# Gate-table stores moved from the scalar queue to the sync queue in quarters, with the block schedule and expert-row sums re-spaced

A Trainium2 kernel in raw Bass, reviewed for correctness before it was run.

## The reference

~~~python
import math
import jax, jax.numpy as jnp
from jax import lax
import numpy as np
D_MODEL = 1024
BATCH = 1
SEQ = 512
DEPTH = 1
DEC_BATCH = 8
DEC_SEQ = 8
PAST_LEN = 4096
PAGE_SIZE = 128
N_META = 16
NORM_EPS = 1e-6
CONV_A_DIM = D_MODEL
CONV_A_W = 3
SSD_INNER = 2 * D_MODEL
SSD_HEADDIM = 64
SSD_HEADS = SSD_INNER // SSD_HEADDIM
SSD_STATE = 128
SSD_GROUPS = 4
SSD_HPG = SSD_HEADS // SSD_GROUPS
SSD_CONV_W = 4
SSD_CONV_DIM = SSD_INNER + 2 * SSD_GROUPS * SSD_STATE
SSD_CHUNK = 128
IN_DIM = 3 * CONV_A_DIM + SSD_INNER + SSD_CONV_DIM + SSD_HEADS + 2 * D_MODEL
PEER_HEADS = 8
N_KEYS = 128
N_EXPERTS = N_KEYS * N_KEYS
PEER_TOPK = 16
PEER_QDIM = 256
PEER_HALF = PEER_QDIM // 2
PEER_BLOCK = 256
kernel_name = 'hybrid_shortconv_ssd_peer_step'
def rmsnorm(x, w):
    xf = x.astype(jnp.float32)
    inv = lax.rsqrt(jnp.mean(xf * xf, axis=-1, keepdims=True) + NORM_EPS)
    return (xf * inv).astype(x.dtype) * w.astype(x.dtype)
def causal_dwconv(x_padded, w):
    c = x_padded.shape[-1]
    return lax.conv_general_dilated(
        x_padded, w.astype(x_padded.dtype)[:, None, :], window_strides=(1,), padding='VALID',
        dimension_numbers=('NWC', 'WIO', 'NWC'), feature_group_count=c)
def split_in_proj(proj):
    sizes = (CONV_A_DIM, CONV_A_DIM, CONV_A_DIM, SSD_INNER, SSD_CONV_DIM, SSD_HEADS, D_MODEL, D_MODEL)
    points = np.cumsum(np.array(sizes))[:-1].tolist()
    return jnp.split(proj, points, axis=-1)
def ssd_chunked(x, dt, a, bm, cm, state0, chunk):
    b, L = x.shape[0], x.shape[1]
    nc = L // chunk
    x = x.reshape(b, nc, chunk, SSD_GROUPS, SSD_HPG, SSD_HEADDIM)
    dt = dt.reshape(b, nc, chunk, SSD_GROUPS, SSD_HPG)
    bm = bm.reshape(b, nc, chunk, SSD_GROUPS, SSD_STATE)
    cm = cm.reshape(b, nc, chunk, SSD_GROUPS, SSD_STATE)
    cum = jnp.cumsum(dt * a, axis=2)
    causal = jnp.tril(jnp.ones((chunk, chunk), dtype=bool))[:, :, None, None]
    seg = cum[:, :, :, None] - cum[:, :, None, :]
    decay = jnp.exp(jnp.where(causal, seg, -jnp.inf))
    cb = jnp.einsum('bcqgn,bckgn->bcqkg', cm, bm)
    w_qk = cb[..., None] * decay * dt[:, :, None]
    y_diag = jnp.einsum('bcqkgh,bckghp->bcqghp', w_qk, x)
    decay_end = jnp.exp(cum[:, :, -1:] - cum)
    chunk_states = jnp.einsum('bckgn,bckgh,bckghp->bcghpn', bm, decay_end * dt, x)
    chunk_decay = jnp.exp(cum[:, :, -1])
    def step(s, inp):
        d, cs = inp
        return d[..., None, None] * s + cs, s
    final, prev = lax.scan(step, state0, (jnp.moveaxis(chunk_decay, 1, 0), jnp.moveaxis(chunk_states, 1, 0)))
    prev = jnp.moveaxis(prev, 0, 1)
    y_off = jnp.einsum('bcqgn,bcghpn,bcqgh->bcqghp', cm, prev, jnp.exp(cum))
    y = (y_diag + y_off).reshape(b, L, SSD_GROUPS, SSD_HPG, SSD_HEADDIM)
    return y, final
def token_mixers(h, conv_a_prev, conv_ssd_prev, ssm_prev, segments,
                 w_in, conv_a_w, w_a_out, ssd_conv_w, ssd_conv_b, ssd_dt_bias, ssd_a_log,
                 ssd_d, ssd_norm_w, w_ssd_out, w_o):
    b, L, _ = h.shape
    dty = h.dtype
    a_b, a_c, a_x, z, xbc, dt_raw, g_a, g_b = split_in_proj(h @ w_in)
    u = a_c * a_x
    u_full = jnp.concatenate([conv_a_prev.astype(dty), u], axis=1)
    br_a = (a_b * causal_dwconv(u_full, conv_a_w)) @ w_a_out
    new_conv_a = u_full[:, u_full.shape[1] - (CONV_A_W - 1):]
    xbc_full = jnp.concatenate([conv_ssd_prev.astype(dty), xbc], axis=1)
    xbc_c = jax.nn.silu(causal_dwconv(xbc_full, ssd_conv_w) + ssd_conv_b.astype(dty))
    new_conv_ssd = xbc_full[:, xbc_full.shape[1] - (SSD_CONV_W - 1):]
    xs, bm, cm = jnp.split(xbc_c, [SSD_INNER, SSD_INNER + SSD_GROUPS * SSD_STATE], axis=-1)
    xh = xs.astype(jnp.float32).reshape(b, L, SSD_GROUPS, SSD_HPG, SSD_HEADDIM)
    bm = bm.astype(jnp.float32).reshape(b, L, SSD_GROUPS, SSD_STATE)
    cm = cm.astype(jnp.float32).reshape(b, L, SSD_GROUPS, SSD_STATE)
    dt = jax.nn.softplus(dt_raw.astype(jnp.float32) + ssd_dt_bias.astype(jnp.float32))
    dt = dt.reshape(b, L, SSD_GROUPS, SSD_HPG)
    a = -jnp.exp(ssd_a_log.astype(jnp.float32)).reshape(SSD_GROUPS, SSD_HPG)
    state = ssm_prev.astype(jnp.float32).reshape(b, SSD_GROUPS, SSD_HPG, SSD_HEADDIM, SSD_STATE)
    ys = []
    start = 0
    for length, chunk in segments:
        y_seg, state = ssd_chunked(xh[:, start:start + length], dt[:, start:start + length], a,
                                   bm[:, start:start + length], cm[:, start:start + length], state, chunk)
        ys.append(y_seg)
        start += length
    y = jnp.concatenate(ys, axis=1) + ssd_d.astype(jnp.float32).reshape(SSD_GROUPS, SSD_HPG, 1) * xh
    gated = (y.reshape(b, L, SSD_INNER) * jax.nn.silu(z.astype(jnp.float32))).reshape(b, L, SSD_GROUPS, -1)
    gated = gated * lax.rsqrt(jnp.mean(gated * gated, axis=-1, keepdims=True) + NORM_EPS)
    yn = gated.reshape(b, L, SSD_INNER).astype(dty) * ssd_norm_w.astype(dty)
    br_b = yn @ w_ssd_out
    merged = jax.nn.sigmoid(g_a) * br_a + jax.nn.sigmoid(g_b) * br_b
    new_ssm = state.reshape(b, SSD_HEADS, SSD_HEADDIM, SSD_STATE).astype(ssm_prev.dtype)
    return merged @ w_o, new_conv_a, new_conv_ssd, new_ssm
def peer(h, w_q, sub_keys, u_tab, v_tab):
    b, L, d = h.shape
    t = h.reshape(-1, d)
    n_tok = t.shape[0]
    n_blk = -(-n_tok // PEER_BLOCK)
    tp = jnp.pad(t, ((0, n_blk * PEER_BLOCK - n_tok), (0, 0))).reshape(n_blk, PEER_BLOCK, d)
    def block(tb):
        q = (tb @ w_q).reshape(PEER_BLOCK, PEER_HEADS, 2, PEER_HALF)
        s = jnp.einsum('thik,hink->thin', q, sub_keys.astype(q.dtype)).astype(jnp.float32)
        s_top, i_top = lax.top_k(s, PEER_TOPK)
        cand = (s_top[:, :, 0, :, None] + s_top[:, :, 1, None, :]).reshape(PEER_BLOCK, PEER_HEADS, PEER_TOPK * PEER_TOPK)
        best_s, best_c = lax.top_k(cand, PEER_TOPK)
        i1 = jnp.take_along_axis(i_top[:, :, 0], best_c // PEER_TOPK, axis=-1)
        i2 = jnp.take_along_axis(i_top[:, :, 1], best_c % PEER_TOPK, axis=-1)
        eid = i1 * N_KEYS + i2
        g = jax.nn.softmax(best_s, axis=-1)
        act = jax.nn.gelu(jnp.einsum('thkd,td->thk', u_tab[eid], tb).astype(jnp.float32), approximate=False)
        return jnp.einsum('thk,thkd->td', (g * act).astype(tb.dtype), v_tab[eid])
    out = lax.map(block, tp).reshape(-1, d)[:n_tok]
    return out.reshape(b, L, d)
def layer(x, conv_a_prev, conv_ssd_prev, ssm_prev, segments, lw):
    (norm_mix_w, w_in, conv_a_w, w_a_out, ssd_conv_w, ssd_conv_b, ssd_dt_bias, ssd_a_log, ssd_d,
     ssd_norm_w, w_ssd_out, w_o, norm_ffn_w, peer_w_q, peer_sub_keys, peer_u, peer_v) = lw
    mix, ca, cs, ss = token_mixers(rmsnorm(x, norm_mix_w), conv_a_prev, conv_ssd_prev, ssm_prev, segments,
                                   w_in, conv_a_w, w_a_out, ssd_conv_w, ssd_conv_b, ssd_dt_bias,
                                   ssd_a_log, ssd_d, ssd_norm_w, w_ssd_out, w_o)
    x = x + mix
    x = x + peer(rmsnorm(x, norm_ffn_w), peer_w_q, peer_sub_keys, peer_u, peer_v)
    return x, ca, cs, ss
def setup_inputs(seed: int = 0) -> dict:
    key = jax.random.key(seed)
    ks = jax.random.split(key, 32)
    f32 = jnp.float32
    nrm = lambda k, shape, scale: jax.random.normal(k, shape, f32) * scale
    dt_init = jnp.exp(jax.random.uniform(ks[10], (DEPTH, SSD_HEADS), f32, math.log(1e-3), math.log(1e-1)))
    return {
        'x_prompt': nrm(ks[0], (BATCH, SEQ, D_MODEL), 1.0),
        'x_sample': nrm(ks[1], (DEC_BATCH, DEC_SEQ, D_MODEL), 1.0),
        'state_conv_a': nrm(ks[2], (DEPTH, DEC_BATCH, CONV_A_W - 1, CONV_A_DIM), 1.0),
        'state_conv_ssd': nrm(ks[3], (DEPTH, DEC_BATCH, SSD_CONV_W - 1, SSD_CONV_DIM), 1.0),
        'state_ssm': nrm(ks[4], (DEPTH, DEC_BATCH, SSD_HEADS, SSD_HEADDIM, SSD_STATE), 0.1),
        'meta_tokens': nrm(ks[5], (N_META, D_MODEL), 1.0),
        'norm_mix_w': 1.0 + nrm(ks[6], (DEPTH, D_MODEL), 0.02),
        'w_in': nrm(ks[7], (DEPTH, D_MODEL, IN_DIM), D_MODEL ** -0.5),
        'conv_a_w': nrm(ks[8], (DEPTH, CONV_A_W, CONV_A_DIM), CONV_A_W ** -0.5),
        'w_a_out': nrm(ks[9], (DEPTH, CONV_A_DIM, D_MODEL), CONV_A_DIM ** -0.5),
        'ssd_conv_w': nrm(ks[11], (DEPTH, SSD_CONV_W, SSD_CONV_DIM), SSD_CONV_W ** -0.5),
        'ssd_conv_b': nrm(ks[12], (DEPTH, SSD_CONV_DIM), 0.01),
        'ssd_dt_bias': dt_init + jnp.log(-jnp.expm1(-dt_init)),
        'ssd_a_log': jnp.log(jax.random.uniform(ks[13], (DEPTH, SSD_HEADS), f32, 1.0, 16.0)),
        'ssd_d': 1.0 + nrm(ks[14], (DEPTH, SSD_HEADS), 0.1),
        'ssd_norm_w': 1.0 + nrm(ks[15], (DEPTH, SSD_INNER), 0.02),
        'w_ssd_out': nrm(ks[16], (DEPTH, SSD_INNER, D_MODEL), SSD_INNER ** -0.5),
        'w_o': nrm(ks[17], (DEPTH, D_MODEL, D_MODEL), D_MODEL ** -0.5),
        'norm_ffn_w': 1.0 + nrm(ks[18], (DEPTH, D_MODEL), 0.02),
        'peer_w_q': nrm(ks[19], (DEPTH, D_MODEL, PEER_HEADS * PEER_QDIM), D_MODEL ** -0.5),
        'peer_sub_keys': nrm(ks[20], (DEPTH, PEER_HEADS, 2, N_KEYS, PEER_HALF), PEER_HALF ** -0.5),
        'peer_u': nrm(ks[21], (DEPTH, N_EXPERTS, D_MODEL), D_MODEL ** -0.5),
        'peer_v': nrm(ks[22], (DEPTH, N_EXPERTS, D_MODEL), PEER_HEADS ** -0.5),
        'norm_final_w': 1.0 + nrm(ks[23], (D_MODEL,), 0.02),
    }
def reference(x_prompt, x_sample, state_conv_a, state_conv_ssd, state_ssm, meta_tokens,
              norm_mix_w, w_in, conv_a_w, w_a_out, ssd_conv_w, ssd_conv_b, ssd_dt_bias, ssd_a_log,
              ssd_d, ssd_norm_w, w_ssd_out, w_o, norm_ffn_w, peer_w_q, peer_sub_keys, peer_u, peer_v,
              norm_final_w):
    bp, s_len = x_prompt.shape[0], x_prompt.shape[1]
    bs, ds_len = x_sample.shape[0], x_sample.shape[1]
    dty = x_prompt.dtype
    meta = jnp.broadcast_to(meta_tokens.astype(dty)[None], (bp, N_META, D_MODEL))
    xp = jnp.concatenate([meta, x_prompt], axis=1)
    xs = x_sample
    seg_prompt = ((N_META, N_META), (s_len, SSD_CHUNK))
    seg_sample = ((ds_len, ds_len),)
    ca_p, cs_p, ss_p, ca_s, cs_s, ss_s = [], [], [], [], [], []
    for l in range(DEPTH):
        lw = (norm_mix_w[l], w_in[l], conv_a_w[l], w_a_out[l], ssd_conv_w[l], ssd_conv_b[l],
              ssd_dt_bias[l], ssd_a_log[l], ssd_d[l], ssd_norm_w[l], w_ssd_out[l], w_o[l],
              norm_ffn_w[l], peer_w_q[l], peer_sub_keys[l], peer_u[l], peer_v[l])
        zero_ca = jnp.zeros((bp, CONV_A_W - 1, CONV_A_DIM), dty)
        zero_cs = jnp.zeros((bp, SSD_CONV_W - 1, SSD_CONV_DIM), dty)
        zero_ss = jnp.zeros((bp, SSD_HEADS, SSD_HEADDIM, SSD_STATE), jnp.float32)
        xp, a1, a2, a3 = layer(xp, zero_ca, zero_cs, zero_ss, seg_prompt, lw)
        xs, b1, b2, b3 = layer(xs, state_conv_a[l], state_conv_ssd[l], state_ssm[l], seg_sample, lw)
        ca_p.append(a1); cs_p.append(a2); ss_p.append(a3)
        ca_s.append(b1); cs_s.append(b2); ss_s.append(b3)
    y_prompt = rmsnorm(xp[:, N_META:], norm_final_w)
    y_sample = rmsnorm(xs, norm_final_w)
    return (y_prompt, y_sample, jnp.stack(ca_p), jnp.stack(cs_p), jnp.stack(ss_p),
            jnp.stack(ca_s), jnp.stack(cs_s), jnp.stack(ss_s))
_drawn_inputs = setup_inputs
def setup_inputs(seed=0):
    import zlib
    import numpy as np
    out = dict(_drawn_inputs(seed))
    spreads = {}
    factors = {'ssd_conv_b': 3.666, 'ssd_norm_w': 8.775, 'norm_final_w': 24.361, 'norm_ffn_w': 12.853}
    for name, (base, spread) in spreads.items():
        noise = np.random.default_rng([zlib.crc32(name.encode()), seed]).standard_normal(out[name].shape)
        drawn = base * np.exp(spread * noise) if base else spread * noise
        out[name] = __import__('jax').numpy.asarray(drawn.astype(out[name].dtype))
    for name, factor in factors.items():
        out[name] = (out[name] * factor).astype(out[name].dtype)
    return out
~~~

## The kernel before

This version passed the check below.

Parts that the change does not touch are left out, as marked.

~~~python
from contextlib import ExitStack
import concourse.bass as bass
from concourse import mybir
ALU = mybir.AluOpType
ACT = mybir.ActivationFunctionType
AX = mybir.AxisListType
F32 = mybir.dt.float32
F32R = mybir.dt.float32r
BF16 = mybir.dt.bfloat16
U32 = mybir.dt.uint32
P = 128
D = 1024
KT = D // P
N_META, SEQ = 16, 512
DEC_B, DEC_L = 8, 8
TP = N_META + SEQ
TS = DEC_B * DEC_L
T = TP + TS
HF = T // 2
HP = TP - HF
TK = T - N_META
HK = TK // 2
EPS = 1e-6
HEADS, HEADDIM, STATE = 32, 64, 128
GROUPS, HPG = 4, 8
GW = HPG * HEADDIM
XT = 2 * D // P
CT = XT + 2 * GROUPS
HA, HS = 2, 3
LA = HA + TP + DEC_B * (HA + DEC_L)
LS = HS + TP + DEC_B * (HS + DEC_L)
CHUNKS = [(0, N_META)] + [(N_META + P * c, P) for c in range(SEQ // P)] + [(TP, TS)]
NC = len(CHUNKS)
PH, NKEYS, TOPK = 8, 128, 16
NS = P
ND = TK - NS
HALF = P // 2
TT = [(ND, PH)] + [(t, PH) for t in range(0, ND - HALF, P)] + [(ND - HALF, PH // 2)]
TB = 16
TW_ = TB // 2
NB = ND // TB
SB = 2 * TB
GI = 8
NG = NKEYS // GI
LOWEST = -3.0e38
NT = 8
NQ = T // NT
UT = [13, 17, 17, 17, 9]
M_TILE = [sum(UT[:j]) for j in range(len(UT) + 1)]
M_TOP = M_TILE[-1]
M_LEAD = M_TOP + 2
UB = [2 - ((b + 1) * 11 // NB - b * 11 // NB) for b in range(NB)]
M_BLOCK = [M_LEAD + sum(UB[:b]) for b in range(NB + 1)]
M_GATE = M_BLOCK[-1]
HS_ = 4
UG = 6
N_PICK = PH * TOPK
DOTS_T = [0, 16, 16, 16, 7]
DOTS_B = [2 + (b % 4 == 3) for b in range(NB)]
D_TAIL = sum(DOTS_T) + sum(DOTS_B)
TAIL = NKEYS - GI
assert M_GATE == TAIL
SEARCH = 6 * 2 * PH * (NKEYS + 192) + 6 * PH * (TOPK * TOPK + 192) + 2304 + 2 * 6400
N_DT, N_XBC, N_A, N_Z, N_GB, N_GA, N_AO, N_SO, N_WO, N_WQ = 1, CT, 3 * KT, XT, KT, KT, KT, 2 * KT, KT, 2 * KT
N_PARK = N_A + N_Z + N_GB
N_PRE = 4
N_RAW = 5
WARM = 20
Q_RAW = 4
XR = -(-T // P)
U_DT = 0
U_PRE = U_DT + N_DT
U_XBC = U_PRE + N_PRE
U_PARK = U_XBC + N_XBC
U_GA = U_PARK + N_PARK - N_PRE
U_AO = U_GA + N_GA
U_SO = U_AO + N_AO
U_WO = U_SO + N_SO
U_WQ = U_WO + N_WO
U_PEER = U_WQ + N_WQ
UNITS = U_PEER + 2 * NKEYS
PARKED = [*range(U_PRE, U_XBC), *range(U_PARK, U_GA)]
L_WO = U_SO + KT
L_SHIFT = U_WO - L_WO
TURN0 = 4
RAW = 4
STORED = [b for q in range(2) for a in range(2) for b in range(4 * a + 2 * q, 4 * a + 2 * q + 2)]
COLS = dict(mix=0, ffn=8, fin=16, ca=24, cs=48, cb=144, sn=168, dd=184)
NCOLS = 200
def dots_of(b):
    d0 = sum(DOTS_T) + sum(DOTS_B[:b])
    return range(d0, d0 + DOTS_B[b])
def tail_dots(u):
    n = N_PICK - D_TAIL
    return range(D_TAIL + u * n // GI, D_TAIL + (u + 1) * n // GI)
def sums_of(i):
    return range((i - GI) * N_PICK // TAIL, (i - GI + 1) * N_PICK // TAIL)
def rows_in_order():
    use = [(k, M_TILE[j] + (i + 1) * UT[j] // (n + 1))
           for j, n in enumerate(DOTS_T) for i, k in enumerate(range(sum(DOTS_T[:j]), sum(DOTS_T[:j + 1])))]
    use += [(k, M_BLOCK[b] + UB[b]) for b in range(NB) for k in dots_of(b)]
    use += [(k, TAIL + 1 + u) for u in range(GI) for k in tail_dots(u)]
    return use + [(N_PICK + k, TAIL + i) for i in range(GI, NKEYS) for k in sums_of(i)]
ROWS = rows_in_order()
PLACE = {k: j for j, (k, _) in enumerate(ROWS)}
def gathers_after(m):
    if m == UT[0] + 1:
        return range(UG)
    return [j + UG for j, (_, c) in enumerate(ROWS) if max(c + 2, UT[0] + 2) == m and j + UG < len(ROWS)]
def trunk(nc, xT, x_rows, units, keys, cols, heads, hist_a, hist_s, ssm_in, rows_u, rows_v,
          yT, new_a, new_s, ssm_p, ssm_s):
    gate_dram = nc.dram_tensor("gate_scratch", [2 * NG, P, NB // 2, GI // 2 * SB], F32).ap()
    spill = nc.dram_tensor("parked_tiles", [N_PARK, P, T], F32).ap()
    act_dram = nc.dram_tensor("activation_scratch", [TAIL, P, ND], F32).ap()
    base = ((nc.sbuf_base + 63) // 64) * 64
    end = nc.sbuf_usable_end
    with ExitStack() as ctx:
        def at(name, off, shape, dt=F32):
            n = 4
            for s in shape[1:]:
                n *= s
            assert base + off + n <= end, (name, off + n, end - base)
            return nc.alloc_sbuf_tensor_at(name, shape, dt, offset=base + off)
        def sem(name):
            return ctx.enter_context(nc.semaphore(name))
        TW = 4 * T
        LSB, LAB = ((4 * w + 31) // 32 * 32 for w in (LS, LA))
        def stack(start):
            pos = [start]
            def put(name, shape, dt=F32):
# ... lines 131 to 134 left out
                pos[0] += (n + 31) // 32 * 32
                return r
            return put, pos
        const, pos = stack(0)
        ident = const("ident", [P, P])
# ... lines 140 to 150 left out
        A_HIST = pos[0]
# ... lines 152 to 155 left out
        R_HT = pos[0]
        R_RING = R_HT + 2 * KT * TW
        R_XS = R_RING + (RAW + 4) * 4 * D
        R1 = R_XS + XT * TW
        R_TMP = R1 + 2 * KT * TW
        R_X = R_TMP + 18400
        R_MA = R_X + KT * TW
# ... lines 163 to 167 left out
        g_lo = at("g_lo", R_HT + KT * TW, [P, KT, TK], F32R)
        raw = at("raw", R_RING, [P, RAW, D])
        w_hi = at("w_hi", R_RING + RAW * 4 * D, [P, 2, D], F32R)
        w_lo = at("w_lo", R_RING + (RAW + 2) * 4 * D, [P, 2, D], F32R)
        x = at("x", R_X, [P, KT, T])
        xs = at("xs", R_XS, [P, XT, T])
# ... lines 174 to 185 left out
        R_C = R1 + 2 * GROUPS * TW
# ... lines 187 to 193 left out
        NE = NC - 1 + DEC_B
# ... lines 195 to 199 left out
        rows.append(at("rows_last", spos[0] + 4 * TW + 3 * 640, [P, D]))
        assert spos[0] + 4 * TW + 3 * 640 + 4 * D <= R_X
        prev = scr("prev", [P, 3, DEC_B // 2, GW])
        wT = scr("wT", [P, HPG, P])
# ... lines 204 to 227 left out
        tk, tpos = stack(R1)
        sc = tk("sc", [P, 2 * PH, NKEYS])
        eq = at("eq", tpos[0], [P, PH, TOPK * TOPK], BF16)
        cand = tk("cand", [P, PH, TOPK * TOPK])
        key_sb = tk("key_sb", [P, 2 * PH, NKEYS])
        top = tk("top", [P, 2 * PH, TOPK])
        topi = tk("topi", [P, 2 * PH, TOPK], U32)
# ... lines 235 to 242 left out
        R_UG = R1 + 2 * 4 * NKEYS * SB
        assert max(tpos[0], R1 + 2 * GI * ND * 4) <= R_UG and R_UG + (UG - 1) * 4 * D <= R_X
        late, lpos = stack(A_HIST)
        e_hi0 = late("e_hi0", [P, D], F32R)
        pick0 = late("pick0", [P, N_PICK])
        dots = late("dots", [P, N_PICK])
        coef = late("coef", [P, N_PICK])
        assert lpos[0] <= R_HT
        mid, mpos = stack(R_MA)
        pickT = mid("pickT", [P, 3, ND])
        ge = [mid(f"ge{i}", [P, ND]) for i in range(2)]
        e_hi1 = mid("e_hi1", [P, D], F32R)
        eid = mid("eid", [P, N_PICK], U32)
        ug = [at(f"ug{i}", R_UG + i * 4 * D, [P, D]) for i in range(UG - 1)] + [mid(f"ug{UG - 1}", [P, D])]
        g_sum = at("g_sum", R_UG, [P, KT, NS])
# ... lines 258 to 260 left out
        oh_2 = at("oh_2", R_XS + 8 * TB * P, [P, 2, TB, P])
        gt = at("gt", R1, [P, 2, NKEYS, SB])
        p_hi = [at("p_hi0", R1, [P, GI, ND], F32R), at("p_hi1", R_HT, [P, GI, ND], F32R)]
        p_lo = [at("p_lo0", R1 + 4 * GI * ND, [P, GI, ND], F32R),
                at("p_lo1", R_HT + 4 * GI * ND, [P, GI, ND], F32R)]
        abuf = at("abuf", R_XS, [P, 2, GI // 2, ND])
        gbuf = at("gbuf", R_XS + 4 * GI * ND, [P, 2, NB // 2, GI // 2, SB])
        yo = at("yo", R_XS, [P, KT, TK])
        ps = ctx.enter_context(nc.psum_tensor("ps", [P, 8, 512], F32))
# ... lines 270 to 283 left out
        pair_banks = [ps[:, 6:8, :], ps[:, 4:6, :]]
        ld = [sem(f"unit_loaded{i}") for i in range(RAW)]
        s_wbeg = sem("split_begun")
        s_whi = sem("weights_hi")
        s_w = sem("weights_split")
        s_unit = sem("unit_used")
        s_accf = [sem("acc0_read"), sem("acc1_read")]
# ... lines 291 to 343 left out
        s_la = sem("gated_line_ready")
        s_vtap = sem("v_first_tap_done")
        s_zl = [sem("silu_z_loaded0"), sem("silu_z_loaded1")]
        s_gbl = [sem("gate_b_loaded0"), sem("gate_b_loaded1")]
        s_vf = sem("v_ready")
        s_vhi = sem("v_hi_ready")
        s_v = sem("v_split")
        s_gz = sem("gated_ready")
        s_nf = sem("group_normed_ready")
        s_nhi = sem("group_normed_hi")
        s_n = sem("group_normed_split")
        s_mf = sem("merge_ready")
        s_mhi = sem("merge_hi")
        s_m = sem("merge_split")
        s_xr = sem("x_reloaded")
        s_x1 = sem("x_after_mixer")
        s_q = sem("queries_ready")
        s_key = sem("keys_loaded")
        s_sc = sem("scores_ready")
        s_scs = sem("scores_copied")
        s_be = sem("softmax_shifted")
        s_bx = sem("softmax_exp")
        s_pk = sem("picks_ready")
        s_pkT = sem("picks_turned")
        s_pks = sem("picks_copied")
        s_eq = sem("one_hots_compared")
        s_oh = sem("one_hots_ready")
        s_ow = sem("one_hots_weighted")
        s_gm = sem("gates_built")
        s_gt = sem("gates_copied")
        s_gs = sem("gates_stored")
        s_gl = [sem("gates_loaded0"), sem("gates_loaded1")]
        s_al = [sem("activations_loaded0"), sem("activations_loaded1")]
        s_as = [sem("activations_stored0"), sem("activations_stored1")]
        s_scf = sem("scores_read")
        s_ehi = sem("expert_weights_hi")
        s_gp = sem("sample_columns_ready")
        s_hr = sem("sample_rows_ready")
        s_eid = sem("expert_ids_ready")
        s_ug = [sem(f"rows_gathered{i}") for i in range(UG)]
        s_ud = sem("rows_read")
        s_act = sem("dots_activated")
        s_osb = sem("sample_outputs_copied")
        s_ot = sem("sample_outputs_turned")
        s_xs = sem("sample_outputs_added")
        s_pm = sem("expert_gated")
        s_phi = sem("expert_hi")
        s_p = sem("expert_split")
        s_x2 = sem("x_after_experts")
        s_yo = sem("y_ready")
        s_yd = sem("y_stored")
        s_out = sem("states_stored")
        block = ctx.enter_context(nc.Block())
        def halves(a):
            return a.rearrange("p (a t) -> p a t", a=2)
        def squares_of(i):
            return sqg[i % 4][:] if i < XT else sq[i % 2][:, 0:TK]
        def kept(a):
            return a[:, N_META:]
        def pieces(a, line, h):
            tail = line[:, h + TP:].rearrange("p (b r) -> p b r", b=DEC_B)
            return [(a[:, 0, :], line[:, h:h + HF]), (a[:, 1, 0:HP], line[:, h + HF:h + TP]),
                    (a[:, 1, HP:HF].rearrange("p (b r) -> p b r", b=DEC_B), tail[:, :, h:])]
        def sample_view(a):
            return a.rearrange("p (b r) -> p b r", b=DEC_B)
        def line_out(cv, h):
            return sample_view(cv[:, h + TP:])[:, :, 0:DEC_L]
        def normed_rows(r, k, n):
            return halves(hf[k % 2][:, 0:n]) if k % 2 else ps[:, 4:6, 0:n // 2]
        def cxb_of(i):
            return 2 if i == 0 else (i - 1) % 2
        def c_(name, i):
            return col[:, COLS[name] + i:COLS[name] + i + 1]
        @block.sync
        def _(sp_):
            sp_.dma_start(col[:], cols).then_inc(s_col, 16)
            sp_.dma_start(raw[:, 0, :], units[0]).then_inc(ld[0], 16)
            for i in range(4):
                sp_.dma_start(x[:, 2 * i:2 * i + 2], xT[:, 2 * i:2 * i + 2]).then_inc(s_x[i], 16)
            sp_.dma_start(raw[:, 1, :], units[1]).then_inc(ld[1], 16)
            for i in range(XR):
                sp_.dma_start(rows[i][:], x_rows[:, i]).then_inc(s_xt[i], 16)
            sp_.dma_start(raw[:, 2, :], units[2]).then_inc(ld[2], 16)
            sp_.dma_start(hd[:, 0:2], heads).then_inc(s_in, 16)
            sp_.dma_start(raw[:, 3, :], units[3]).then_inc(ld[3], 16)
            sp_.dma_start(hista[:], hist_a).then_inc(s_in, 16)
            sp_.dma_start(hists[:], hist_s).then_inc(s_in, 16)
            def stream(n, r):
                sp_.wait_ge(s_w, n - RAW + 1)
                sp_.dma_start(raw[:, r, :], units[bass.ds(n, 1)].rearrange("a p k -> (a p) k")).then_inc(ld[r], 16)
            with sp_.Fori(1, UNITS // RAW) as i:
                for r in range(RAW):
                    stream(i * RAW + r, r)
            for n in range(UNITS // RAW * RAW, UNITS):
                sp_.wait_ge(s_w, n - RAW + 1)
                sp_.dma_start(raw[:, n % RAW, :], units[n]).then_inc(ld[n % RAW], 16)
        @block.gpsimd
        def _(pool):
            chain = [0]
            def link(ins):
                chain[0] += 1
                ins.then_inc(s_pc, 1)
                pool.wait_ge(s_pc, chain[0])
            pool.memset(ones, 1.0)
            pool.memset(ident[:], 0.0)
            pool.memset(causal[:], 1.0)
            pool.memset(smask[:], 1.0)
            pool.iota(iota_i[:], [[1, P]], base=0, channel_multiplier=0)
            link(pool.memset(rowmask[:], 1.0))
            pool.affine_select(out=ident[:], in_=ident[:], compare_op=ALU.not_equal, fill=1.0, base=0,
                               pattern=[[-1, P]], channel_multiplier=1)
            pool.affine_select(out=causal[:], in_=causal[:], compare_op=ALU.is_ge, fill=0.0, base=0,
                               pattern=[[1, P]], channel_multiplier=-1)
            pool.affine_select(out=smask[:], in_=smask[:], compare_op=ALU.is_ge, fill=0.0, base=0,
                               pattern=[[DEC_L, DEC_B], [1, DEC_L]], channel_multiplier=-1)
            link(pool.affine_select(out=rowmask[:], in_=rowmask[:], compare_op=ALU.is_ge, fill=0.0, base=0,
                                    pattern=[[-DEC_L, DEC_B]], channel_multiplier=1))
            pool.affine_select(out=smask[:], in_=smask[:], compare_op=ALU.is_ge, fill=0.0, base=0,
                               pattern=[[-DEC_L, DEC_B], [0, DEC_L]], channel_multiplier=1)
            pool.tensor_copy(iota[:], iota_i[:])
            pool.affine_select(out=rowmask[:], in_=rowmask[:], compare_op=ALU.is_ge, fill=0.0,
                               base=DEC_L - 1, pattern=[[DEC_L, DEC_B]], channel_multiplier=-1)\
                .then_inc(s_c, 1)
            def split_unit(r, s, landed, used, hi_done):
                pool.wait_ge(ld[r], landed)
                if used is not None:
                    pool.wait_ge(s_unit, used)
                pool.sem_inc(s_wbeg, 1)
                pool.tensor_scalar(w_hi[:, s, :], raw[:, r, :], 1.0, 1.0, ALU.mult, ALU.mult).then_inc(s_whi, 1)
                pool.wait_ge(s_whi, hi_done)
                pool.tensor_tensor(w_lo[:, s, :], raw[:, r, :], w_hi[:, s, :].bitcast(F32), ALU.subtract)\
                    .then_inc(s_w, 1)
            for n in range(RAW):
                split_unit(n, n % 2, 16, n - 1 if n >= 2 else None, n + 1)
            with pool.Fori(1, U_PEER // RAW) as i:
                for r in range(RAW):
                    split_unit(r, r % 2, i * 16 + 16, i * RAW + r - 1, i * RAW + r + 1)
            for n in range(U_PEER // RAW * RAW, U_PEER):
                split_unit(n % RAW, n % 2, 16 * (n // RAW + 1), n - 1, n + 1)
            def gather(j):
                if j >= UG:
                    pool.wait_ge(s_ud, j - UG + 1)
                k = ROWS[j][0]
                table, k = (rows_u, k) if k < N_PICK else (rows_v, k - N_PICK)
                pool.indirect_dma_start(
                    out=ug[j % UG][:], out_offset=None, in_=table,
                    in_offset=bass.IndirectOffsetOnAxis(ap=eid[:, k:k + 1], axis=0)).then_inc(s_ug[j % UG], 16)
            for m in range(2 * NKEYS):
                n = U_PEER + m
                pool.wait_ge(s_ehi, m + 1)
                pool.wait_ge(s_unit, n - 1)
                pool.tensor_tensor(w_lo[:, n % 2, :], raw[:, n % RAW, :], e_hi[m % HS_].bitcast(F32), ALU.subtract)\
                    .then_inc(s_w, 1)
                if m == UT[0] + 1:
                    pool.wait_ge(s_eid, 1)
# ... lines 499 to 501 left out
        def _(pe):
# ... lines 503 to 518 left out
            def part(n, k0, k1, mov=(h_hi, h_lo), L=None):
                L = n if L is None else L
                if k0 == 0:
                    if L >= 2:
                        pe.wait_ge(s_accf[L % 2], L // 2)
                    pe.wait_ge(s_w, n + 1)
                unit(n, L, *mov, ks=(k0, k1))
            def tile(n, L, mov_hi, mov_lo, units_=1):
                if L >= 2:
                    pe.wait_ge(s_accf[L % 2], L // 2)
                for u in range(units_):
                    pe.wait_ge(s_w, n + u + 1)
                    unit(n + u, L, mov_hi, mov_lo, u * KT, u == 0, u == units_ - 1)
            def square_sum(i, first, last_one):
# ... lines 533 to 556 left out
            def first_tile(n, L, mov, ready):
                units_ = mov[0].shape[1] // KT
                for k in range(KT * units_):
# ... lines 560 to 563 left out
                    if k1 == 0:
                        pe.wait_ge(s_w, n + u + 1)
                    unit(n + u, L, *mov, u * KT, u == 0, u == units_ - 1, ks=(k1, k1 + 1))
            def as_ready(n, L, mov, ready, count):
# ... lines 568 to 600 left out
            for c, (t0, n) in enumerate(CHUNKS):
                sample = c == NC - 1
                for g in range(GROUPS):
                    s = c * GROUPS + g
                    ch = slice(t0, t0 + n)
                    Bg, Cg = bc[:, g, ch], bc[:, GROUPS + g, ch]
                    ys = s - GROUPS
# ... lines 608 to 663 left out
                    if sample:
                        for q_ in range(4):
# ... lines 666 to 669 left out
                            for a in range(2):
                                half = slice(a * n // 2, (a + 1) * n // 2)
                                last = mm(pair_banks[q_ % 2][:, a, :], bTm[half, 4 * a + q_, :], xde[half, :],
                                          start=True, stop=True)
# ... lines 674 to 724 left out
            pe.wait_ge(s_key, 16)
            L0 = U_PEER - L_SHIFT
            def expert_unit(m, c, half, mov, t0, parts=None):
                par = (L0 + c) % 2
                pe.wait_ge(s_w, U_PEER + 1 + m)
                pe.wait_ge(s_accf[par], half)
                hi, lo = e_hi[c], w_lo[:, (U_PEER + c) % 2, :]
                for k in range(KT):
                    if parts:
# ... lines 734 to 754 left out
            for j in range(len(TT)):
# ... lines 756 to 762 left out
                if j:
                    if j + 1 < len(TT):
                        pe.wait_ge(s_scs, j + 2)
                    pe.wait_ge(s_pk, j + 1)
                    parts = [slice(0, P)] if TT[j][1] == PH else [slice(0, HALF), slice(HALF, P)]
                    for i in range(3):
                        for p_ in parts:
# ... lines 770 to 772 left out
            def gates(b, par, first):
                pe.wait_ge(s_oh, b + 1)
                pe.wait_ge(s_ow, b + 1)
                if not first:
                    pe.wait_ge(s_gt, b)
                for j in range(TB):
                    last = mm(ps[:, 4 + j // 4, j % 4 * P:(j % 4 + 1) * P], oh_g[:, par, j, :], oh_2[:, par, j, :],
                              start=True, stop=True)
                last.then_inc(s_gm, 1)
            for m in range(M_TOP, M_LEAD):
                activations(m)
            pe.wait_ge(s_pks, len(TT) - 1)
            for b in range(NB):
                gates(b, b % 2, b == 0)
                for m in range(M_BLOCK[b], M_BLOCK[b + 1]):
                    activations(m)
            for m in range(M_GATE, NKEYS):
                activations(m)
            def outputs(g, par):
                with pe.Fori(0, KT // HS_) as j:
                    pe.wait_ge(s_p, g * GI + GI)
                    for c in range(HS_):
                        expert_unit(g * KT + j * HS_ + (NKEYS + c), c, g * (KT // 2) + j * 2 + (L0 + NKEYS + c) // 2,
                                    (p_hi[par], p_lo[par]), 0)
            for u in range(KT):
                m = NKEYS + u
                expert_unit(m, m % HS_, (L0 + m) // 2, (p_hi[0], p_lo[0]), 0, s_p if u == 0 else None)
            outputs(1, 1)
            with pe.Fori(1, NG // 2 - 1) as i:
                for par in range(2):
                    outputs(i * 2 + par, par)
            outputs(NG - 2, 0)
            pe.wait_ge(s_osb, 1)
            for k in range(KT):
                last = pe.transpose(turned_rows[:, k], osb[:, k * P:(k + 1) * P], ident[:])
            last.then_inc(s_ot, 1)
            outputs(NG - 1, 1)
            added_squares(2 + GROUPS)
            spread_out(2 + GROUPS)
        @block.scalar
        def _(act):
# ... lines 814 to 999 left out
            def group_squares(g):
# ... lines 1001 to 1005 left out
                else:
                    i0 = 4 * (g - 2)
                    b0 = N_A + N_Z + i0
                    act.dma_start(sgb[:, i0:i0 + 4, :], spill[b0:b0 + 4, :, 0:TK].rearrange("a p t -> p a t"))\
                        .then_inc(s_gbl[g - 2], 16)
            act.wait_ge(s_unit, U_AO)
# ... lines 1012 to 1030 left out
            def query_copy(j, out):
                L = U_WQ - L_SHIFT + j
                act.wait_ge(s_unit, U_WQ + j + 1)
                return act.activation(halves(out), acck[L % 2], ACT.Copy)
            def unscaled_query(j):
                query_copy(j, qu[:, j, :]).then_inc(s_qu, 1)
# ... lines 1037 to 1048 left out
            def expert_hi(m, i=None, quads=1):
                n = U_PEER + m
                step = 0 if i is None else i * (4 * quads)
                act.wait_ge(ld[n % RAW], 16 * (n // RAW + 1) + (step * 4 if i is not None else 0))
                act.wait_ge(s_unit, n - HS_ + 1 + step)
                act.activation(e_hi[m % HS_], raw[:, n % RAW, :], ACT.Copy).then_inc(s_ehi, 1)
            for j in range(Q_RAW, N_WQ):
                link(query_copy(j, q[:, j, :]))
# ... lines 1057 to 1061 left out
                if j >= N_WQ - HS_:
                    expert_hi(j - (N_WQ - HS_))
            L0 = U_PEER - L_SHIFT
            def gelu(m, half, b, first=False):
                par = (L0 + b) % 2
                if not first and m < TAIL:
                    act.wait_ge(s_as[b], half * 16)
                act.wait_ge(s_unit, U_PEER + 1 + m)
                if m >= TAIL:
                    u = m - TAIL
                    act.activation(abuf[:, u // 4, u % 4, :], accp[par], ACT.Gelu).then_inc(s_accf[par], 1)
                    return
                act.activation(ge[b][:], accp[par], ACT.Gelu).then_inc(s_accf[par], 1)
                act.wait_ge(s_accf[par], (L0 + b) // 2 + 1 + half)
                act.dma_start(act_dram[bass.ds(m, 1)].rearrange("a p t -> (a p) t"), ge[b][:])\
                    .then_inc(s_as[b], 16)
            def activated(m):
                gelu(m, m // 2, m % 2, m < 2)
                expert_hi(m + HS_)
            def scores_out(j):
                nb = TT[j][1] // 2
                act.wait_ge(s_sc, j + 1)
                if j:
                    act.wait_ge(s_scf, j)
                act.activation(sc[:, 0:4 * nb].rearrange("p (a b) k -> p a (b k)", a=nb), ps[:, 4:4 + nb, :],
                               ACT.Copy).then_inc(s_scs, 1)
            scores_out(0)
            for j in range(len(TT)):
                m0, n = M_TILE[j], UT[j]
                heads = TT[j][1]
                for m in range(m0, m0 + n):
                    if m == m0 + n // 2 and j + 1 < len(TT):
                        scores_out(j + 1)
                    if m == m0 + 3 * n // 4 + 1:
                        act.wait_ge(s_be, j + 1)
                        act.activation(best[:, 0:heads], best[:, 0:heads], ACT.Exp).then_inc(s_bx, 1)
                    activated(m)
                if j:
                    act.wait_ge(s_pkT, j)
                    n = P if heads == PH else HALF
                    act.activation(pickT[:, :, TT[j][0]:TT[j][0] + n],
                                   S0[:, 0:3 * P].rearrange("p (a t) -> p a t", a=3)[:, :, 0:n],
                                   ACT.Copy).then_inc(s_pks, 1)
            def gates_out(b):
                B, part_ = b // 2, b % 2
                act.wait_ge(s_gm, b + 1)
                if B >= 2 and part_ == 0:
                    act.wait_ge(s_gs, 16 * (B - 1))
                act.activation(gt[:, B % 2, :, part_ * TB:(part_ + 1) * TB],
                               ps[:, 4:8, :].rearrange("p a (t i) -> p i (a t)", i=P),
                               ACT.Copy).then_inc(s_gt, 1)
                if part_:
                    act.wait_ge(s_gt, b + 1)
                    act.dma_start(gate_dram[:, :, B].rearrange("g p a -> p g a"),
                                  gt[:, B % 2].rearrange("p (g i) t -> p g (i t)", g=2 * NG)).then_inc(s_gs, 16)
            def weigh(b):
                act.wait_ge(s_eq, b + 1)
                for j in range(TW_, TB):
                    oh = oh_g[:, b % 2, j, :]
                    t = b * TB + j
                    last = act.activation(oh, oh, ACT.Copy, scale=pickT[:, 2, t:t + 1])
                last.then_inc(s_ow, 1)
            activated(M_TOP)
            act.wait_ge(s_pks, len(TT) - 1)
            weigh(0)
            activated(M_TOP + 1)
            for b in range(NB):
                gates_out(b)
                if b + 1 < NB:
                    weigh(b + 1)
                for m in range(M_BLOCK[b], M_BLOCK[b + 1]):
                    activated(m)
            def load_acts(g, hb):
                act.dma_start(abuf[:, hb], act_dram[bass.ds((g - 1) * GI + hb * (GI // 2), GI // 2)]
                              .rearrange("m p t -> p m t")).then_inc(s_al[hb], 16)
            def load_gates(g, hb):
                act.dma_start(gbuf[:, hb].rearrange("p b i t -> p b (i t)"),
                              gate_dram[bass.ds(g * 2 + hb, 1)].rearrange("a p b i -> (a p) b i"))\
                    .then_inc(s_gl[hb], 16)
            def load_half(g, hb):
                load_acts(g, hb)
                load_gates(g, hb)
            def hi_part(g, u, par):
                act.wait_ge(s_pm, g * GI + u + 1)
                act.activation(p_hi[par][:, u, :], abuf[:, u // 4, u % 4, :], ACT.Copy).then_inc(s_phi, 1)
            for u in range(GI):
                activated(TAIL + u)
                if u < 2:
                    act.wait_ge(s_gs, 16 * (NB // 2))
                    load_gates(0, u)
                hi_part(0, u, 0)
                if u == 5:
                    act.wait_ge(s_as[0], 8 * TAIL)
                    act.wait_ge(s_as[1], 8 * TAIL)
                    act.wait_ge(s_p, GI // 2)
                    load_half(1, 0)
            act.wait_ge(s_ud, N_PICK)
            act.activation(dots[:], dots[:], ACT.Gelu).then_inc(s_act, 1)
            act.wait_ge(s_p, GI)
            load_half(1, 1)
            def group(g, par, load, i=None):
                g0 = par if i is not None else g
                for u in range(GI):
                    hi_part(g, u, par)
                    expert_hi(NKEYS + (g0 - 1) * GI + u + HS_, i, 4)
                    if load and u % 4 == 3:
                        act.wait_ge(s_p, g * GI + u + 1)
                        load_half(g + 1, u // 4)
            group(1, 1, True)
            with act.Fori(1, NG // 2 - 1) as i:
                group(i * 2, 0, True, i)
                group(i * 2 + 1, 1, True, i)
            group(NG - 2, 0, True)
            group(NG - 1, 1, False)
            act.wait_ge(s_ud, 2 * N_PICK)
            act.activation(osb[:].rearrange("p (a t) -> p a t", a=2), acc_rows, ACT.Copy).then_inc(s_osb, 1)
            for m in range(2 * NKEYS - HS_, 2 * NKEYS):
                expert_hi(m)
            act.wait_ge(s_xs, 1)
            for k in range(KT):
                act.wait_ge(s_x2, GI * (NG - 1) + k + 1)
                square(KT + XT + k, kept(x[:, k, :]))
            deviation(2 + GROUPS)
# ... lines 1185 to 1190 left out
        def _(dve):
# ... lines 1192 to 1205 left out
            def diagonals(nq, n, i):
                return tt_(spread[0:nq, 0:n * nq].rearrange("p (a b) -> p a b", a=n),
                           ident[0:nq, 0:nq].unsqueeze(1).to_broadcast([nq, n, nq]),
                           i.unsqueeze(2).to_broadcast([nq, n, nq]), ALU.mult)
# ... lines 1210 to 1225 left out
            def normed(r, w, out_lo, out_hi, beside=None):
                n = out_lo.shape[2]
                for k in range(KT + 1):
# ... lines 1229 to 1239 left out
                    if beside:
                        beside(k)
            def unscaled_lo(i0, w, k, hi, lo):
                dve.wait_ge(s_uhi, i0 + k + 1)
                stt(lo[:, k, :], x[:, k, T - lo.shape[2]:], c_(w, k), hi[:, k, :].bitcast(F32), ALU.mult, ALU.subtract)\
                    .then_inc(s_u, 1)
# ... lines 1246 to 1266 left out
            def scale_parked(k):
                b = {0: 0, 4: 1, 7: 2}.get(k)
                if b is None:
                    return
                scale_stage(b)
            def scale_stage(b):
# ... lines 1273 to 1292 left out
            for i in range(4):
                part_ = slice(HEADS * i, HEADS * (i + 1))
                last = stt(dq[32:64, i * wq:(i + 1) * wq], pk[0][part_, :], 0.0, pkp[1][part_, :], ALU.max, ALU.add)
            link(last)
            link(ts_(sp[1][:], dq[32:64, :], hd[0:HEADS, 2:3], -1.0, ALU.mult, ALU.mult))
# ... lines 1298 to 1321 left out
            for j in range(CT):
                line, cv = line_s[j % 2], cv_s[j % 2]
                W = LS - HS
# ... lines 1325 to 1340 left out
            for c, (t0, n) in enumerate(CHUNKS):
                sample = c == NC - 1
                mask = smask[:].rearrange("p b r -> p (b r)") if sample else causal[0:n, 0:n]
                for g in range(GROUPS):
                    s = c * GROUPS + g
                    hs = slice(g * HPG, (g + 1) * HPG)
                    def per_head(i, w, n=n):
                        return dqT[0:n, c, i * 32 + g * HPG:i * 32 + (g + 1) * HPG].unsqueeze(2)\
                            .to_broadcast([n, HPG, w])
                    if c == 0:
# ... lines 1351 to 1417 left out
            for i in range(KT):
                W = LA - HA
# ... lines 1420 to 1422 left out
                C, X, B = (cxb[cxb_of(i)][:, a, :] for a in range(3))
# ... lines 1424 to 1467 left out
            for j in range(KT):
                L = U_SO + j
# ... lines 1470 to 1486 left out
            for j in range(KT):
                L = L_WO + j
# ... lines 1489 to 1512 left out
            def top16(vals, idx, src, rows, cols, step):
                for i in range(rows):
                    last = dve.max(vals[:, i, 0:8], src[:, i, :])
                    step(cols)
                link(last)
# ... lines 1518 to 1522 left out
                for i in range(rows):
                    last = dve.max(vals[:, i, 8:16], src[:, i, :])
                    step(cols)
                link(last)
# ... lines 1527 to 1538 left out
            def row_sum(k):
                rows = row_landed(N_PICK + k)
                if k:
                    dve.wait_ge(s_ud, PLACE[N_PICK + k])
                    stt(acc_rows, rows, coef[:, k:k + 1], acc_rows, ALU.mult, ALU.add).then_inc(s_ud, 1)
                else:
# ... lines 1545 to 1611 left out
            for b in range(NB):
                if b + 1 < NB:
                    one_hots(b + 1, (b + 1) % 2)
                for d in dots_of(b):
                    row_dot(d)
            dve.wait_ge(s_gt, NB)
            L0 = U_PEER - L_SHIFT + NKEYS
            def add_tile(g, u):
                p_ = (L0 + u) % 2
                dve.wait_ge(s_unit, g * KT + (U_PEER + NKEYS + u + 1))
                xu = x[:, u, N_META:N_META + ND]
                tt_(xu, xu, accp[p_], ALU.add).then_inc(s_x2, 1)
# ... lines 1624 to 1670 left out
def inputs_of(x_prompt, x_sample, state_conv_a, state_conv_ssd, state_ssm, meta_tokens, norm_mix_w, w_in,
# ... lines 1672 to 1674 left out
    A = lambda a: np.asarray(a)
# ... lines 1676 to 1708 left out
    heads = np.ascontiguousarray(np.tile(np.stack([A(ssd_dt_bias)[0], A(ssd_a_log)[0]], 1), (P // HEADS, 1)))
# ... lines 1710 to 1717 left out
OUTS = dict(yT=(P, KT, TK), new_a=(P, KT, 1 + DEC_B, HA), new_s=(P, CT, 1 + DEC_B, HS),
# ... lines 1719 to 1729 left out
def kernel(**inputs):
# ... lines 1731 to 1735 left out
    args = [nc.dram_tensor(k, a.shape, mybir.dt.from_np(a.dtype), kind="ExternalInput").ap()
            for k, a in arrays.items()]
    args += [nc.dram_tensor(k, s, F32, kind="ExternalOutput").ap() for k, s in OUTS.items()]
# ... lines 1739 to 1742 left out
~~~

## The change

The change takes the gate-table stores off ScalarE's instruction stream. The sync engine now issues them between weight-unit loads, as four smaller DMAs per pair of blocks, so that no single large store delays the weight stream. Completion is tracked with one semaphore per `gt` buffer. The gate blocks are squeezed to end one expert unit before the tail, so the last stores can drain. The value-row sums start half a group later, which gives the pick activations and coefficients time to be ready.

~~~diff
--- before.py
+++ after.py
@@ -48,9 +48,9 @@
 UT = [13, 17, 17, 17, 9]
 M_TILE = [sum(UT[:j]) for j in range(len(UT) + 1)]
 M_TOP = M_TILE[-1]
 M_LEAD = M_TOP + 2
-UB = [2 - ((b + 1) * 11 // NB - b * 11 // NB) for b in range(NB)]
+UB = [2 - ((b + 1) * 12 // NB - b * 12 // NB) for b in range(NB)]
 M_BLOCK = [M_LEAD + sum(UB[:b]) for b in range(NB + 1)]
 M_GATE = M_BLOCK[-1]
 HS_ = 4
 UG = 6
@@ -58,9 +58,10 @@
 DOTS_T = [0, 16, 16, 16, 7]
 DOTS_B = [2 + (b % 4 == 3) for b in range(NB)]
 D_TAIL = sum(DOTS_T) + sum(DOTS_B)
 TAIL = NKEYS - GI
-assert M_GATE == TAIL
+assert M_GATE == TAIL - 1
+GQ = 4
 SEARCH = 6 * 2 * PH * (NKEYS + 192) + 6 * PH * (TOPK * TOPK + 192) + 2304 + 2 * 6400
 N_DT, N_XBC, N_A, N_Z, N_GB, N_GA, N_AO, N_SO, N_WO, N_WQ = 1, CT, 3 * KT, XT, KT, KT, KT, 2 * KT, KT, 2 * KT
 N_PARK = N_A + N_Z + N_GB
 N_PRE = 4
@@ -93,9 +94,10 @@
 def tail_dots(u):
     n = N_PICK - D_TAIL
     return range(D_TAIL + u * n // GI, D_TAIL + (u + 1) * n // GI)
 def sums_of(i):
-    return range((i - GI) * N_PICK // TAIL, (i - GI + 1) * N_PICK // TAIL)
+    i0 = GI + GI // 2
+    return range(max(i - i0, 0) * N_PICK // (NKEYS - i0), max(i - i0 + 1, 0) * N_PICK // (NKEYS - i0))
 def rows_in_order():
     use = [(k, M_TILE[j] + (i + 1) * UT[j] // (n + 1))
            for j, n in enumerate(DOTS_T) for i, k in enumerate(range(sum(DOTS_T[:j]), sum(DOTS_T[:j + 1])))]
     use += [(k, M_BLOCK[b] + UB[b]) for b in range(NB) for k in dots_of(b)]
@@ -370,9 +372,9 @@
         s_oh = sem("one_hots_ready")
         s_ow = sem("one_hots_weighted")
         s_gm = sem("gates_built")
         s_gt = sem("gates_copied")
-        s_gs = sem("gates_stored")
+        s_gs = [sem("gates_stored0"), sem("gates_stored1")]
         s_gl = [sem("gates_loaded0"), sem("gates_loaded1")]
         s_al = [sem("activations_loaded0"), sem("activations_loaded1")]
         s_as = [sem("activations_stored0"), sem("activations_stored1")]
         s_scf = sem("scores_read")
@@ -430,9 +432,25 @@
             sp_.dma_start(hists[:], hist_s).then_inc(s_in, 16)
             def stream(n, r):
                 sp_.wait_ge(s_w, n - RAW + 1)
                 sp_.dma_start(raw[:, r, :], units[bass.ds(n, 1)].rearrange("a p k -> (a p) k")).then_inc(ld[r], 16)
-            with sp_.Fori(1, UNITS // RAW) as i:
+            def store_gates(B, i):
+                sp_.wait_ge(s_gt, 2 * B + 2)
+                gs = slice(2 * NG // GQ * i, 2 * NG // GQ * (i + 1))
+                sp_.dma_start(gate_dram[gs, :, B].rearrange("g p a -> p g a"),
+                              gt[:, B % 2].rearrange("p (g i) t -> p g (i t)", g=2 * NG)[:, gs]).then_inc(s_gs[B % 2], 16)
+            i0, i1 = (U_PEER + M_LEAD) // RAW, -(-(U_PEER + TAIL + GI) // RAW)
+            with sp_.Fori(1, i0) as i:
+                for r in range(RAW):
+                    stream(i * RAW + r, r)
+            for n in range(i0 * RAW, i1 * RAW):
+                sp_.wait_ge(s_w, n - RAW + 1)
+                sp_.dma_start(raw[:, n % RAW, :], units[n]).then_inc(ld[n % RAW], 16)
+                for B in range(NB // 2):
+                    for i in range(GQ):
+                        if n == U_PEER + M_BLOCK[2 * B + 1] + 6 + (i * 3 // GQ if B + 1 < NB // 2 else 0):
+                            store_gates(B, i)
+            with sp_.Fori(i1, UNITS // RAW) as i:
                 for r in range(RAW):
                     stream(i * RAW + r, r)
             for n in range(UNITS // RAW * RAW, UNITS):
                 sp_.wait_ge(s_w, n - RAW + 1)
@@ -1105,16 +1123,12 @@
             def gates_out(b):
                 B, part_ = b // 2, b % 2
                 act.wait_ge(s_gm, b + 1)
                 if B >= 2 and part_ == 0:
-                    act.wait_ge(s_gs, 16 * (B - 1))
+                    act.wait_ge(s_gs[B % 2], 16 * GQ * (B // 2))
                 act.activation(gt[:, B % 2, :, part_ * TB:(part_ + 1) * TB],
                                ps[:, 4:8, :].rearrange("p a (t i) -> p i (a t)", i=P),
                                ACT.Copy).then_inc(s_gt, 1)
-                if part_:
-                    act.wait_ge(s_gt, b + 1)
-                    act.dma_start(gate_dram[:, :, B].rearrange("g p a -> p g a"),
-                                  gt[:, B % 2].rearrange("p (g i) t -> p g (i t)", g=2 * NG)).then_inc(s_gs, 16)
             def weigh(b):
                 act.wait_ge(s_eq, b + 1)
                 for j in range(TW_, TB):
                     oh = oh_g[:, b % 2, j, :]
@@ -1130,8 +1144,10 @@
                 if b + 1 < NB:
                     weigh(b + 1)
                 for m in range(M_BLOCK[b], M_BLOCK[b + 1]):
                     activated(m)
+            for m in range(M_GATE, TAIL):
+                activated(m)
             def load_acts(g, hb):
                 act.dma_start(abuf[:, hb], act_dram[bass.ds((g - 1) * GI + hb * (GI // 2), GI // 2)]
                               .rearrange("m p t -> p m t")).then_inc(s_al[hb], 16)
             def load_gates(g, hb):
@@ -1146,9 +1162,10 @@
                 act.activation(p_hi[par][:, u, :], abuf[:, u // 4, u % 4, :], ACT.Copy).then_inc(s_phi, 1)
             for u in range(GI):
                 activated(TAIL + u)
                 if u < 2:
-                    act.wait_ge(s_gs, 16 * (NB // 2))
+                    for i in range(2):
+                        act.wait_ge(s_gs[i], 16 * GQ * (NB // 4))
                     load_gates(0, u)
                 hi_part(0, u, 0)
                 if u == 5:
                     act.wait_ge(s_as[0], 8 * TAIL)
~~~

## The check

The check is the build for the chip, then a run in the instruction-level simulator with its race detector on. The run must end, and the outputs must be finite and agree with the reference within bounds. The ways it can end:

A. it passes
B. a data race: two accesses to the same memory (SBUF, PSUM or DRAM) that nothing orders, a PSUM bank conflict among them
C. a semaphore race: a wait that different increments can meet, or an increment or clear that is not ordered with a wait and can change what the wait sees
D. deadlock or hang: instructions wait on each other for ever, whether the build finds the cycle, the simulator stops, or the run times out
E. NaN or inf turns up in an output or on the way
F. wrong values: finite, but they differ from the reference by more than the check allows
G. a read of memory that was never written or still holds another tile's data, or an access out of bounds
H. the build refuses the kernel: no space, an operand or instruction that the hardware rules do not allow, or a check of the builder such as low-precision accumulation
I. the chip stops the program with an error

## The review, before the run

Constants: `U_PEER` = 129, `M_LEAD` = 75, `NB` = 28, `TAIL` = 120, `UNITS` = 385. The new `UB` repeats 2,2,1,2,1,2,1, which sums to 44. `M_GATE` is therefore 119 and the new assert holds.

**Stream coverage.** `i0` = 204//4 = 51 and `i1` = ceil(257/4) = 65. The first loop loads units 4..203, the unrolled part 204..259, the second loop 260..383, and the remainder 384. No unit is lost or repeated, and `n % RAW` equals the old `r`.

**Stores issued.** `M_BLOCK[2B+1]` runs 77, 80, 83, …, 115, 118. Stores sit at unit offsets +6, +6, +7, +8; B=13 issues all four at 118+6 = 124, n = 253. The first is at n = 212. All 56 lie inside 204..259, each is matched once, and B order is kept.

**Deadlock through the sync queue (least trusted place).**
- `store_gates` blocks later loads on `s_gt >= 2B+2`. ScalarE reaches `gates_out(2B+1)` after `activated(M_BLOCK[2B+1]-1)`, whose `expert_hi` needs loads only through `M_BLOCK[2B+1]+3`. Loads through +6 are already issued.
- In the other direction, `gates_out(2B)` waits for the stores of B-2, the last of which follows load `M_BLOCK[2B-3]+8`. Units through `M_BLOCK[2B]-1` are finished on PE by then, so splits reach at least `M_BLOCK[2B]+1` and loads `M_BLOCK[2B]+5`. Three consecutive blocks always span at least 4 units, so 3 is satisfied.
- In the tail, ScalarE at u=0 waits for B=13. That needs load 124, hence the split of m=120, which depends on nothing after that wait.

**`gt` reuse.** ScalarE writes and sync DMAs read after `s_gt`. ScalarE rewrites after `s_gs[B % 2] >= 16*GQ*(B//2)`. B=2 needs 64, exactly the four stores of B=0. Stores of B=2 cannot start before `gates_out(5)`, which follows that wait, so no foreign increment can satisfy it. The final wait is 64·7 = 448 on each semaphore, and there are seven even and seven odd B.

**Aliases of `gt`.** `p_hi0` starts at `R1` and `p_lo0` directly behind it, both over `gt`. ScalarE writes `p_hi0` only after the final `s_gs` waits. The visible parts do not show the wait in front of VectorE's `p_lo0` write; it should follow the high part through `s_phi`. `gate_dram` is read by `load_gates` only after both semaphores are full. The `[gs, :, B]` slices are disjoint.

**Shapes.** Source and destination are both [128, 8, 128] with contiguous 512-byte runs. Both sides are legal DMA memory.

**The extra unit.** PE already runs `range(M_GATE, NKEYS)`. ScalarE gains `range(M_GATE, TAIL)`, so m=119 is evaluated and stored. Each `s_as` still reaches 60·16 = 960 = `8 * TAIL`.

**Row schedule.**
- `sums_of` is empty for i = 8..11, gives k=0 at i=12, and ends with 126 and 127 at i=127. All 128 sums occur once and in order.
- The `c` values in `ROWS` stay nondecreasing: block rows end at 119, tail rows run 121..128, sums start at 132.
- Pool's wait for a consumed row comes two units after that row's nominal step, as before.
- At the end, PE stops on `s_osb` after unit 247, so Pool can reach m=249. Row 255 is gathered after row 249 (k=121, i=122, c=242), at m=244. That is safe.

**Block rows.** `dots_of(b)` follows `one_hots(b+1)`, which should need only gates through b-1. Pool waits for those rows at `M_BLOCK[b+1]+2`, later than that, so no cycle forms.

**Numerics.** Summation order is unchanged, and no tile is read before it is written.

Remaining risk lies in VectorE code that is not shown: a use of `s_gs` as a single semaphore, or an ordering that relied on the sums starting at step 8. The visible lines give no sign of either.

A 86%, B 4%, C 2%, D 4%, E 0.5%, F 1%, G 0.5%, H 1.5%, I 0.5%.

Forecast: A

## The result

The version passed the check. It also gave the right result on a Trainium2 chip.

## An earlier try

An earlier version of this change failed with a semaphore race:

~~~text
SemaphoreRace: Activation (I-16345) waits for semaphore $209 gates_stored >= 64, which can be met by SP (I-281) (incremented it to 64) and also by SP (I-291) (incremented it to 112): on hardware the wait may pass after either.
~~~

From that version to this one:

~~~diff
--- before.py
+++ after.py
@@ -367,19 +367,19 @@
         s_bx = sem("softmax_exp")
         s_pk = sem("picks_ready")
         s_pkT = sem("picks_turned")
         s_pks = sem("picks_copied")
         s_eq = sem("one_hots_compared")
         s_oh = sem("one_hots_ready")
         s_ow = sem("one_hots_weighted")
         s_gm = sem("gates_built")
         s_gt = sem("gates_copied")
-        s_gs = sem("gates_stored")
+        s_gs = [sem("gates_stored0"), sem("gates_stored1")]
         s_gl = [sem("gates_loaded0"), sem("gates_loaded1")]
         s_al = [sem("activations_loaded0"), sem("activations_loaded1")]
         s_as = [sem("activations_stored0"), sem("activations_stored1")]
         s_scf = sem("scores_read")
         s_ehi = sem("expert_weights_hi")
         s_gp = sem("sample_columns_ready")
         s_hr = sem("sample_rows_ready")
         s_eid = sem("expert_ids_ready")
         s_ug = [sem(f"rows_gathered{i}") for i in range(UG)]
@@ -431,19 +431,19 @@
             sp_.dma_start(hista[:], hist_a).then_inc(s_in, 16)
             sp_.dma_start(hists[:], hist_s).then_inc(s_in, 16)
             def stream(n, r):
                 sp_.wait_ge(s_w, n - RAW + 1)
                 sp_.dma_start(raw[:, r, :], units[bass.ds(n, 1)].rearrange("a p k -> (a p) k")).then_inc(ld[r], 16)
             def store_gates(B, i):
                 sp_.wait_ge(s_gt, 2 * B + 2)
                 gs = slice(2 * NG // GQ * i, 2 * NG // GQ * (i + 1))
                 sp_.dma_start(gate_dram[gs, :, B].rearrange("g p a -> p g a"),
-                              gt[:, B % 2].rearrange("p (g i) t -> p g (i t)", g=2 * NG)[:, gs]).then_inc(s_gs, 16)
+                              gt[:, B % 2].rearrange("p (g i) t -> p g (i t)", g=2 * NG)[:, gs]).then_inc(s_gs[B % 2], 16)
             i0, i1 = (U_PEER + M_LEAD) // RAW, -(-(U_PEER + TAIL + GI) // RAW)
             with sp_.Fori(1, i0) as i:
                 for r in range(RAW):
                     stream(i * RAW + r, r)
             for n in range(i0 * RAW, i1 * RAW):
                 sp_.wait_ge(s_w, n - RAW + 1)
                 sp_.dma_start(raw[:, n % RAW, :], units[n]).then_inc(ld[n % RAW], 16)
                 for B in range(NB // 2):
                     for i in range(GQ):
@@ -1118,19 +1118,19 @@
                     act.wait_ge(s_pkT, j)
                     n = P if heads == PH else HALF
                     act.activation(pickT[:, :, TT[j][0]:TT[j][0] + n],
                                    S0[:, 0:3 * P].rearrange("p (a t) -> p a t", a=3)[:, :, 0:n],
                                    ACT.Copy).then_inc(s_pks, 1)
             def gates_out(b):
                 B, part_ = b // 2, b % 2
                 act.wait_ge(s_gm, b + 1)
                 if B >= 2 and part_ == 0:
-                    act.wait_ge(s_gs, 16 * GQ * (B - 1))
+                    act.wait_ge(s_gs[B % 2], 16 * GQ * (B // 2))
                 act.activation(gt[:, B % 2, :, part_ * TB:(part_ + 1) * TB],
                                ps[:, 4:8, :].rearrange("p a (t i) -> p i (a t)", i=P),
                                ACT.Copy).then_inc(s_gt, 1)
             def weigh(b):
                 act.wait_ge(s_eq, b + 1)
                 for j in range(TW_, TB):
                     oh = oh_g[:, b % 2, j, :]
                     t = b * TB + j
                     last = act.activation(oh, oh, ACT.Copy, scale=pickT[:, 2, t:t + 1])
@@ -1157,19 +1157,20 @@
             def load_half(g, hb):
                 load_acts(g, hb)
                 load_gates(g, hb)
             def hi_part(g, u, par):
                 act.wait_ge(s_pm, g * GI + u + 1)
                 act.activation(p_hi[par][:, u, :], abuf[:, u // 4, u % 4, :], ACT.Copy).then_inc(s_phi, 1)
             for u in range(GI):
                 activated(TAIL + u)
                 if u < 2:
-                    act.wait_ge(s_gs, 16 * GQ * (NB // 2))
+                    for i in range(2):
+                        act.wait_ge(s_gs[i], 16 * GQ * (NB // 4))
                     load_gates(0, u)
                 hi_part(0, u, 0)
                 if u == 5:
                     act.wait_ge(s_as[0], 8 * TAIL)
                     act.wait_ge(s_as[1], 8 * TAIL)
                     act.wait_ge(s_p, GI // 2)
                     load_half(1, 0)
             act.wait_ge(s_ud, N_PICK)
             act.activation(dots[:], dots[:], ACT.Gelu).then_inc(s_act, 1)
~~~

## Why

**Reuse of `gt`: the earlier try decides this.** That try counted all stores on one semaphore and waited `act.wait_ge(s_gs, 16 * GQ * (B - 1))`. The reported threshold of 64 is the wait at B=2, because 16·4·1 = 64.

At that point ScalarE is in `gates_out(4)`. `gates_out(3)`, earlier in its code, has already satisfied `sp_.wait_ge(s_gt, 2 * B + 2)` for B=1. The four stores of B=0 and the four of B=1 can therefore all be in flight.

The tool names increments to 64 and to 112, the fourth and the seventh at 16 each. In issue order the fourth is the last quarter of B=0 and the seventh is the third quarter of B=1. After the fourth come load 86, two stores, load 87 and the seventh store itself, each a wait and a DMA. That is ten instructions, matching I-281 to I-291.

Quarters of B=1 could thus make up the count while a quarter of B=0 still reads `gt[:, 0]`, which ScalarE is about to rewrite.

The version that passed increments `s_gs[B % 2]` and waits `16 * GQ * (B // 2)`. At B=2 the even semaphore can be raised only by the four stores of B=0. The next even stores need `s_gt >= 6`, which comes from `gates_out(5)`, after this wait in ScalarE's code. The value 64 then means that all four quarters are done. Two slots and two semaphores carry the same argument to every later B.

**Last reuse and `gate_dram`.** `p_hi0` lies over `gt` at `R1`. Before `load_gates(0, u)` and the first `hi_part`, ScalarE waits for both semaphores at 16·4·7 = 448, for seven even and seven odd pairs. Waiting on the even one alone would leave the last pair, B=13, unordered (not run).

**Stores in front of weight loads.** A store for B sits behind load `M_BLOCK[2 * B + 1] + 6` or later. It waits for `gates_out(2B+1)`. Ahead of that call, ScalarE's deepest need is `expert_hi(M_BLOCK[2B+1] + 3)`, whose load sync has already issued.

The other direction is `gates_out(2B)`, which waits for the stores of B−2. The last of these follows load `M_BLOCK[2B-3] + 8`. The finished expert units let loads reach at least `M_BLOCK[2B] + 5`. Three blocks span at least four units, so there is a step to spare. Stores placed much later could close a cycle: ScalarE waiting on a store, sync waiting on a split, and the split waiting on a unit that needs ScalarE (not run).

For B=13 all four stores stand behind load 124. ScalarE's `activated(120)` contains `expert_hi(124)`, which needs that same load, and it precedes the final wait on `s_gs`.

**The unit left between blocks and tail.** PE already runs from `M_GATE`. The new ScalarE loop `for m in range(M_GATE, TAIL)` supplies m=119. Without it, `s_as[1]` would get 59·16 = 944 increments against the wait for `8 * TAIL` = 960, and the kernel would hang at the latest there (not run).

**Row sums.** `sums_of` is empty for i = 8 to 11. From 12 to 127 it covers 0 to 127 once, in order, so the additions keep their order.

**Not settled.** The version before the change also counted on one semaphore, with one store per pair issued by ScalarE, and passed. Nothing printed says why the detector accepted that. The wait ahead of VectorE's `p_lo0` write is in omitted lines. No timing is given, so any gain from the change is not shown.

## On a chip

A simulator pass is not a run on real engines with several DMAs in flight. The Trainium skill's page "DMA: Bandwidth & Descriptors" says each DMA's semaphore count is built from up to 16 engines that finish independently, so a shared count can pass early. Here the version also gave the right result on a Trainium2 chip, which confirms the case run but not every interleaving.

## The review in hindsight

The forecast was right. The step that decided it is the one on `gt` reuse: "Stores of B=2 cannot start before `gates_out(5)`, which follows that wait, so no foreign increment can satisfy it." It asks which increments can be outstanding at the wait, and that is the very question on which the earlier try failed with a single semaphore.

The sync-queue count was also done with numbers and in code order. Its bound on reachable loads is cautious: PE does not need `gates_out(2B)` before running the first unit of block 2B, so the real slack can be larger. That does not weaken the conclusion. The order in front of VectorE's `p_lo0` write was rightly marked as not visible.

## What to carry to other kernels

When one transfer is split into several, or moved to another queue, list at each wait every DMA on that semaphore that may already be issued. If DMAs of a later buffer, or of the same buffer's next use, can stand in for any of the counted increments, reaching the threshold does not show that the earlier transfer is done. Give each buffer in flight its own semaphore, and wait for the full count of all its parts. The failed try here and the Trainium skill's page "DMA: Bandwidth & Descriptors" both support this.
